# A change to a kernel

A Trainium2 kernel in raw Bass. Each change is traced through the code before it is run; then its result is given, and at the end why.

## The inputs

From the reference program:

~~~python
D_MODEL = 1024
BATCH = 1
SEQ = 256
DEPTH = 2
CHUNK = 64
Q_BLOCK = 128
ROPE_THETA = 10000.0
EPS = 1e-6
A_HEADS = 4
A_HEAD_DIM = 64
A_V_DIM = 2 * A_HEAD_DIM
B_HEADS = 8
B_KV_HEADS = 2
B_HEAD_DIM = 64
WINDOW = 128
WINDOW_CHUNKS = WINDOW // CHUNK
A_Q = A_HEADS * 2 * A_HEAD_DIM
A_K = A_HEADS * 2 * A_HEAD_DIM
A_V = A_HEADS * A_V_DIM
B_Q = B_HEADS * B_HEAD_DIM
B_K = B_KV_HEADS * B_HEAD_DIM
B_V = B_KV_HEADS * B_HEAD_DIM
L0_IN = A_Q + A_K + A_V + B_Q + B_K + B_V
L0_OUT = A_V + B_Q
L0_SPLIT = (A_Q, A_Q + A_K, A_Q + A_K + A_V, A_Q + A_K + A_V + B_Q,
            A_Q + A_K + A_V + B_Q + B_K)
C_HEADS = 16
C_Q_RANK = 256
C_KV_RANK = 128
C_NOPE = 64
C_ROPE = 32
C_V = 64
C_QK = C_NOPE + C_ROPE
C_IN = C_Q_RANK + C_KV_RANK + C_ROPE
C_OUT = C_HEADS * C_V
D_FF = 2816
N_EXPERTS = 8
TOP_K = 2
D_FF_EXPERT = 3584
kernel_name = "hybrid_diff_swa_mla_moe_trunk"
_drawn_inputs = setup_inputs
def setup_inputs(seed: int = 0) -> dict:
    key = jax.random.key(seed)
    ks = jax.random.split(key, 32)
    def w(k, shape, fan_in):
        return jax.random.normal(k, shape, jnp.float32) * fan_in ** -0.5
    def gain(k, n):
        return 1.0 + 0.05 * jax.random.normal(k, (n,), jnp.float32)
    return {
        "x": jax.random.normal(ks[0], (BATCH, SEQ, D_MODEL), jnp.float32),
        "l0_norm_attn": gain(ks[1], D_MODEL),
        "l0_w_in": w(ks[2], (D_MODEL, L0_IN), D_MODEL),
        "l0_a_q_norm": gain(ks[3], A_HEAD_DIM),
        "l0_a_k_norm": gain(ks[4], A_HEAD_DIM),
        "l0_a_lambda": 0.1 * jax.random.normal(ks[5], (4, A_HEAD_DIM), jnp.float32),
        "l0_a_subln": gain(ks[6], A_V_DIM),
        "l0_b_q_norm": gain(ks[7], B_HEAD_DIM),
        "l0_b_k_norm": gain(ks[8], B_HEAD_DIM),
        "l0_b_sinks": 0.5 * jax.random.normal(ks[9], (B_HEADS,), jnp.float32),
        "l0_w_out": w(ks[10], (L0_OUT, D_MODEL), L0_OUT),
        "l0_norm_ffn": gain(ks[11], D_MODEL),
        "l0_ffn_w_gu": w(ks[12], (D_MODEL, 2 * D_FF), D_MODEL),
        "l0_ffn_w_down": w(ks[13], (D_FF, D_MODEL), D_FF),
        "l1_norm_attn": gain(ks[14], D_MODEL),
        "l1_c_w_in": w(ks[15], (D_MODEL, C_IN), D_MODEL),
        "l1_c_q_lora_norm": gain(ks[16], C_Q_RANK),
        "l1_c_kv_lora_norm": gain(ks[17], C_KV_RANK),
        "l1_c_w_uq": w(ks[18], (C_Q_RANK, C_HEADS * C_QK), C_Q_RANK),
        "l1_c_w_ukv": w(ks[19], (C_KV_RANK, C_HEADS * (C_NOPE + C_V)), C_KV_RANK),
        "l1_c_q_norm": gain(ks[20], C_QK),
        "l1_c_k_norm": gain(ks[21], C_QK),
        "l1_c_w_out": w(ks[22], (C_OUT, D_MODEL), C_OUT),
        "l1_norm_ffn": gain(ks[23], D_MODEL),
        "l1_router": w(ks[24], (D_MODEL, N_EXPERTS), D_MODEL),
        "l1_exp_w_gu": w(ks[25], (N_EXPERTS, D_MODEL, 2 * D_FF_EXPERT), D_MODEL),
        "l1_exp_w_down": w(ks[26], (N_EXPERTS, D_FF_EXPERT, D_MODEL), D_FF_EXPERT),
    }
def setup_inputs(seed=0):
    import zlib
    import numpy as np
    out = dict(_drawn_inputs(seed))
    spreads = {}
    factors = {'l0_b_q_norm': 4.691,
     'l0_b_k_norm': 4.711,
     'l0_b_sinks': 8.0,
     'l1_c_q_lora_norm': 3.955,
     'l1_c_kv_lora_norm': 3.08,
     'l1_c_q_norm': 8.0,
     'l1_c_k_norm': 4.146}
    for name, (base, spread) in spreads.items():
        noise = np.random.default_rng([zlib.crc32(name.encode()), seed]).standard_normal(out[name].shape)
        drawn = base * np.exp(spread * noise) if base else spread * noise
        out[name] = __import__('jax').numpy.asarray(drawn.astype(out[name].dtype))
    for name, factor in factors.items():
        out[name] = (out[name] * factor).astype(out[name].dtype)
    return out
~~~

## The kernel

This version passes the check below. Parts that the changes do not touch are left out, as marked.

~~~python
import math
import numpy as np
import concourse.bass as bass
from concourse import mybir
from contextlib import ExitStack
P = 128
D = 1024
SEQ = 256
NT = SEQ // P
KC = D // P
CHUNK = 64
EPS = 1e-6
# ... lines 13 to 15 left out
ZB_Q, ZB_K, ZB_V = 1536, 2048, 2176
L0_IN = 2304
N_QK_A, N_QK_B = 16, 10
C_HEADS, C_NOPE, C_ROPE, C_V = 16, 64, 32, 64
# ... lines 20 to 23 left out
NE, FFE = 8, 3584
LAM_INIT = 0.8 - 0.6 * math.exp(-0.3 * 0)
NEG = -1.0e30
COLS = 512
RING = 6
SLOTS = 3
PIECE = 2048
# ... lines 31 to 54 left out
        for kind in ("ffn_g", "ffn_u"):
# ... lines 56 to 63 left out
GROUP = 32
# ... lines 65 to 74 left out
EXP = expert_order()
NU = len(EXP)
HOMES = 18
LATE_HOMES = 3
EARLY = ((3104, 3616, 5472, 5984), (768, 16928, 4288, 4960))
EARLY_USES = 4
PLACES = HOMES + len(EARLY)
# ... lines 82 to 84 left out
GROUPS_AT = (3, 2, 3, 3, 2, 3, 3, 2)
# ... lines 86 to 91 left out
    runs = []
# ... lines 93 to 98 left out
SLOT0 = [GROUP * sum(GROUPS_AT[:i]) for i in range(NE + 1)]
RUNS = ((0, 1), (1, 2), (2, 4), (4, 5), (5, 7), (7, 8))
BLOCK0 = (0, 128, 256, 384, 512, 608, SLOT0[NE])
# ... lines 102 to 104 left out
SPLIT_BLOCKS = len(BLOCK0) - 2
# ... lines 106 to 119 left out
def groups_before(p, i):
    if p == 0:
        return sum(GROUPS_AT[:i])
    return sum(GROUPS_AT) + NG * (NE * (p - 1) + i)
# ... lines 124 to 128 left out
def scatters_before(p, i):
    if p == 0:
        return 4 * sum(at < i for at in SCATTER_AT) + (4 if i > NE else 0)
    return 4 * len(SCATTER_AT) + 4 + 4 * (NE + 1) * (p - 1) + 4 * i
def loop_transfers(n):
    return NU // LOOP_HOMES, n // LOOP_HOMES + 1
STREAM = IN0 + OUT0 + FFN + IN1 + UKV + UQ + OUT1
FILL_LATE = {"AB": 3, "C": 0}
FILL = {"AB": (9, 3, 3, 3, 7), "C": (3, 3, 3, 3, 1)}
# ... lines 138 to 143 stand in the diff
U0 = len(STREAM)
SLAB_HOMES = 15
RING_FIRST = 2
HOME_OF = [14] + [(U0 - RING + i) % RING for i in range(RING_FIRST)]
HOME_OF += range(SLAB_HOMES, SLAB_HOMES + LATE_HOMES)
HOME_OF += [(U0 - RING + i) % RING for i in range(RING_FIRST, RING)]
for _i in range(SLOTS):
    HOME_OF += [RING + (U0 - SLOTS + _i) % SLOTS, RING + SLOTS + (U0 - SLOTS + _i) % SLOTS]
HOME_OF += [12, 13]
EARLY_HOME = SLAB_HOMES + LATE_HOMES
for _i in range(len(EARLY)):
    HOME_OF.insert(1 + RING_FIRST + LATE_HOMES + 2 + _i, EARLY_HOME + _i)
assert len(HOME_OF) == PLACES and len(set(HOME_OF)) == PLACES
KEPT = [q for q in range(PLACES) if HOME_OF[q] < EARLY_HOME]
ALL_ROUNDS = EARLY_USES * PLACES
LAST_EARLY = ALL_ROUNDS - PLACES + max(q for q in range(PLACES) if HOME_OF[q] >= EARLY_HOME)
def place(m):
    return m % PLACES if m < ALL_ROUNDS else KEPT[(m - ALL_ROUNDS) % HOMES]
def freed_by(m):
# ... lines 163 to 168 stand in the diff
        return (m // PLACES + 1) * (len(runs_of(EARLY[k - EARLY_HOME])) if k >= EARLY_HOME else 1)
    return EARLY_USES + 1 + (m - ALL_ROUNDS) // HOMES
LOOP_Q = [q for q in range(PLACES) if HOME_OF[q] < SLAB_HOMES][:LOOP_HOMES]
def first(pieces):
    return STREAM.index(pieces[0])
def piece_floats(piece):
    return PIECE if piece[0].startswith("ffn_d") else (piece[3] - piece[2]) * piece[4]
X_NORM0, X_MERGE0, X_NORM1 = 0, 4, 8
X_FFN = 12
X_NORM2 = X_FFN + NT * FFN_CHUNKS
X_LORA = X_NORM2 + 4
# ... lines 180 to 186 stand in the diff
def piece_halves(u):
    name, _, c0, c1, w = STREAM[u]
    n = piece_floats(STREAM[u])
    if name not in GAIN_AT and n == COLS:
        return (((0, n, None),),)
# ... lines 192 to 194 left out
    if c1 - c0 == 1:
        m = n // 2 if n == PIECE else n
# ... lines 197 to 205 left out
def build(nc, A):
# ... lines 207 to 209 left out
    with ctx:
        def sb(name, shape, dt=f32):
            return ctx.enter_context(nc.sbuf_tensor(name, shape, dt))
        def sem(name):
            return ctx.enter_context(nc.semaphore(name))
        sb("slab", [P, 15 * PIECE])
        arena = sb("arena", [P, 17696])
# ... lines 217 to 230 left out
        ident = sb("ident", [P, P])
# ... lines 232 to 255 left out
        def home(k):
            if k < SLAB_HOMES:
                return homes[:, k, :]
            o = 2048 + (k - SLAB_HOMES) * PIECE
            return arena2[:, o:o + PIECE]
# ... lines 261 to 283 left out
        qkT0 = arena2[:, 0:13 * SEQ].rearrange("p (s n) -> p s n", s=13)
        qT1 = arena2[:, 0:16 * SEQ].rearrange("p (s n) -> p s n", s=16)
        kT1 = arena2[:, 16 * SEQ:32 * SEQ].rearrange("p (s n) -> p s n", s=16)
        z1 = arena2[:, 16 * SEQ:16 * SEQ + NT * C_IN].rearrange("p (t n) -> p t n", t=NT)
        x_cols = arena3[:, 0:KC * SEQ].rearrange("p (c n) -> p c n", c=KC)
        logits_T = arena3[:, 2048:2048 + SEQ]
        idle = arena2[:, 0:COLS]
        onehot = home(SLAB_HOMES)[:, 0:NT * NE * CAP].rearrange("p (t e s) -> p t e s", t=NT, e=NE)
# ... lines 292 to 304 stand in the diff
        sq = arena3[:, 0:1024]
        k_sq = arena3[:, 0:1024]
        q_sq = arena2[:, 2560:4096]
        probs = arena3[:, 0:2048].rearrange("p (b s m n) -> p b s m n", b=2, s=2, m=2)
        probsT = tabs[:, 0:1024].rearrange("p (b m n) -> p b m n", b=2, m=4)
# ... lines 310 to 316 left out
        PS = ctx.enter_context(nc.psum_tensor("PS", [P, 8, COLS], f32))
        def bank(b):
            return PS[:, b, :]
        x_loaded = [sem(f"x_loaded{t}") for t in range(NT)]
        gains_loaded = sem("gains_loaded")
        idle_set = sem("idle_set")
        ident_loaded = sem("ident_loaded")
        early_loaded = sem("early_loaded")
# ... lines 325 to 330 stand in the diff
        used = sem("pieces_used")
        neg_half_set = sem("neg_half_set")
        tabs_built = sem("tabs_built")
        pool_step = sem("pool_step")
        dve_step = sem("dve_step")
# ... lines 336 to 381 left out
        onehot_ready = sem("onehot_ready")
        scat_transposed = sem("scat_transposed")
        scat_ready = sem("scat_ready")
# ... lines 385 to 388 left out
        home_loaded = [sem(f"home_loaded{i}") for i in range(PLACES)]
# ... lines 390 to 397 left out
        y_summed = sem("y_summed")
        y_odd = sem("y_odd")
        y_ready = sem("y_ready")
        scatT_ready = sem("scatT_ready")
        scattered = sem("scattered")
        scat_added = sem("scat_added")
        flag_ready = sem("flag_ready")
        order_ready = sem("order_ready")
        stored = sem("stored")
        block = ctx.enter_context(nc.Block())
        def per(value, e, step):
            return value if e is None else e * step + value
# ... lines 410 to 413 left out
        def _(sp):
            def load(u, src, n):
                if u >= RING:
                    sp.wait_ge(lo_ready, 2 * (u - RING + 1))
                sp.dma_start(ring[:, u % RING, 0:n], src).then_inc(ring_loaded[u % RING], 16)
            def fill(q, n, e):
                if HOME_OF[q] >= EARLY_HOME:
                    for j0, o, j1 in runs_of(EARLY[HOME_OF[q] - EARLY_HOME]):
                        sp.dma_start(arena[:, o:o + (j1 - j0) * COLS],
                                     A["expert_tiles"][e, n, :, j0 * COLS:j1 * COLS]).then_inc(home_loaded[q], 16)
                    return
                sp.dma_start(home(HOME_OF[q]), A["expert_tiles"][e, n]).then_inc(home_loaded[q], 16)
            for t in range(NT):
                sp.dma_start(x[:, t, :], A["x"][0, t * P:(t + 1) * P, :]).then_inc(x_loaded[t], 16)
# ... lines 428 to 430 left out
            def first_free(m):
                k = HOME_OF[m]
                if m == 0:
                    sp.wait_ge(used, first(FFN) + len(FFN))
                elif k >= EARLY_HOME:
                    sp.wait_ge(pv_done, 32)
                elif k >= SLAB_HOMES:
                    sp.wait_ge(scored, 16)
                elif k < RING:
                    sp.wait_ge(lo_ready, 2 * (U0 - (U0 - 1 - k) % RING))
                elif k < RING + 2 * SLOTS:
                    sp.wait_ge(used, U0 - (U0 - 1 - (k - RING)) % SLOTS)
                else:
                    sp.wait_ge(used, U0)
            def expert_at(i):
                return sp.value_load(ids_i[0:1, i:i + 1], min_val=0, max_val=NE - 1)
            def main_pass():
                e = 0
                for i in range(NE):
                    if i:
                        if i == 1:
                            sp.wait_ge(order_ready, 1)
                        e = expert_at(i)
                    for n in range(NU):
                        m = i * NU + n
                        if m < PLACES:
# ... lines 457 to 463 stand in the diff
                    for n in range(NU):
                        m = i * NU + n
# ... lines 466 to 480 stand in the diff
                    more_pass(p)
                    store(p)
                sp.wait_ge(stored, 64 * PASSES)
            sp.wait_ge(stored, 64)
        @block.gpsimd
        def _(pool):
# ... lines 487 to 491 left out
            for k, name in enumerate(("l0_a_q_norm", "l0_a_k_norm", "l0_b_q_norm", "l0_b_k_norm")):
                pool.dma_start(raw_gains[:, k, :], A[name].partition_broadcast(P)).then_inc(tab_in, 16)
            for t in range(NT):
                pool.dma_start(rope[:, t, :], A["rope"][t * P:(t + 1) * P, :]).then_inc(tab_in, 16)
            pool.dma_start(arena3[:, D + 256:D + 512],
                           A["l0_a_lambda"].rearrange("k d -> (k d)").partition_broadcast(P)).then_inc(tab_in, 16)
            pool.dma_start(subln[:, :], A["l0_a_subln"].partition_broadcast(P)).then_inc(early_loaded, 16)
            pool.dma_start(sinks[:, 0, :], A["l0_b_sinks"].partition_broadcast(P)).then_inc(early_loaded, 16)
            pool.dma_start(rw, A["router_cols"]).then_inc(early_loaded, 16)
            pool.dma_start(slot_of[:, :, :], A["slot_of"]).then_inc(early_loaded, 16)
# ... lines 502 to 535 left out
            pool.dma_start(raw_gains1[:, 0, :], A["l1_c_q_norm"].partition_broadcast(P)).then_inc(lora_loaded, 16)
            pool.dma_start(raw_gains1[:, 1, :], A["l1_c_k_norm"].partition_broadcast(P)).then_inc(lora_loaded, 16)
# ... lines 538 to 544 left out
            half = C_ROPE // 2
# ... lines 546 to 559 left out
            pool.dma_start(triu, A["triu"]).then_inc(moe_loaded, 16)
            pool.dma_start(iota, A["iota"]).then_inc(moe_loaded, 16)
            pool.dma_start(arena1[:, 384:448], A["tie"]).then_inc(moe_loaded, 16)
            pool.dma_start(arena1[:, 448:480], A["order"]).then_inc(moe_loaded, 16)
# ... lines 564 to 572 left out
        def _(a):
# ... lines 574 to 578 left out
            def split_piece(u, n):
                a.wait_ge(ring_loaded[u % RING], 16 * (u // RING + 1))
                if u >= SLOTS:
                    a.wait_ge(used, u - SLOTS + 1)
                halves = piece_halves(u)
                for half in halves:
                    for o0, o1, g in half:
                        hi, src = w_hi[:, u % SLOTS, o0:o1], ring[:, u % RING, o0:o1]
# ... lines 587 to 595 left out
            def after(u, task=None):
                if task is not None:
                    a.wait_ge(used, u + 1)
# ... lines 599 to 683 left out
            for i, (_, n, c0, c1, w) in enumerate(IN0):
                def task():
                    q = IN0_ORDER.index(n)
                    for t in range(NT):
                        if q == 0:
                            a.wait_ge(rstd_ready, R_NORM0 + t + 1)
                        dst, src = z[:, t, n * COLS:n * COLS + w], bank((4 + 2 * q + t) % 8)[:, 0:w]
                        if n * COLS == ZB_Q:
                            dst = dst.rearrange("p (s m d) -> p m s d", s=4, m=2)
                            src = src.rearrange("p (m s d) -> p m s d", s=4, m=2)
# ... lines 694 to 763 left out
            for t in range(NT):
                if t == 0:
                    a.wait_ge(first_tile, F_IN1)
                else:
                    a.wait_ge(used, first(IN1) + len(IN1))
# ... lines 769 to 781 left out
            for t in range(NT):
# ... lines 783 to 785 left out
                else:
                    a.wait_ge(used, first(UKV) + 1)
                kb = k1[:, t, :].rearrange("p (s n) -> p s n", n=C_QK)
                o = R_OFF[R_LORA + t]
                for n in range(4):
                    src = bank(4 * t + n).rearrange("p (s n) -> p s n", n=C_NOPE + C_V)
# ... lines 792 to 800 left out
            def query_copies(t):
# ... lines 802 to 804 left out
                else:
                    a.wait_ge(used, first(UQ) + len(UQ))
# ... lines 807 to 815 left out
            def last_values():
                vb = v1[:, 1, :].rearrange("p (s n) -> p s n", n=C_V)
                o = R_OFF[R_LORA + 1]
                for n in range(4):
                    src = bank(4 + n).rearrange("p (s n) -> p s n", n=C_NOPE + C_V)
# ... lines 821 to 848 left out
            for t in range(NT):
                o = R_OFF[R_NORM3 + t]
                a.wait_ge(rstd_ready, R_NORM3 + t + 1)
                a.activation(h[:, t, :], x[:, t, :], ACT.Copy, scale=stat[:, o:o + 1]).then_inc(h_ready, 1)
# ... lines 853 to 857 left out
            def copy_tokens(i0):
# ... lines 859 to 862 left out
                for q, b in enumerate(banks):
                    a.wait_ge(gathered, gathered_through(i0) - len(banks) + q + 1)
                    for j in range(per_bank):
                        c = per_bank * q + j
                        a.activation(xT[:, c, :], bank(b)[:, j * n:(j + 1) * n], ACT.Copy,
                                     scale=gains[:, G_MOE + c:G_MOE + c + 1]).then_inc(xT_ready, 1)
            def copy_tokens_loop(p, i, e=None):
                xT = tokens_in[:, 0:KC * CAP].rearrange("p (c n) -> p c n", c=KC)
                for b in range(2):
                    a.wait_ge(gathered, per(gathered_through(NE) + 2 * (NE * (p - 1) + i) + b + 1, e, 2))
                    for j in range(4):
                        c = 4 * b + j
                        a.activation(xT[:, c, :], bank(b)[:, j * CAP:(j + 1) * CAP], ACT.Copy,
                                     scale=gains[:, G_MOE + c:G_MOE + c + 1]).then_inc(xT_ready, 1)
# ... lines 877 to 889 stand in the diff
                a.activation(y_hi[0:n, :], y_blocks[b % 2][0:n, :], ACT.Copy, scale=slot_gates[0:n, b:b + 1])\
                    .then_inc(y_hi_ready, 1)
            def copy_scatters_loop(p):
                for b in range(4):
                    a.wait_ge(scat_transposed, 3 + 4 * (p - 1) + b + 1)
                    a.activation(scatT_all[0:CAP, 2 * b:2 * b + 2, :],
                                 bank(SCAT_BANKS[b])[0:CAP, :].rearrange("p (e n) -> p e n", e=2), ACT.Copy)\
                        .then_inc(scat_ready, 1)
            def expert(p, i, e, ng, last):
                ub = U0 + (NE * p + i) * NU
                gu_banks = GU_BANKS if p or i else GU_BANKS0
                gb = groups_before(p, i)
                sets_b = 4 * (gb - NE * p - i)
                def set_done(k, g, last):
                    if g < ng - 1:
                        a.wait_ge(set_summed, per(sets_b + (ng - 1) * k + g + 1, e, 4 * (NG - 1)))
                    else:
                        a.wait_ge(used, per(ub + last + 1, e, NU))
                if p == 0 and i in SCATTER_AT:
                    a.wait_ge(y_ready, 2 * gb)
                    split_results(SCATTER_AT[i])
                for k in range(SETS):
# ... lines 912 to 919 left out
                    if k == 0 and p:
                        a.wait_ge(scattered, per(scatters_before(p, i) + 4, e, 4))
                        a.wait_ge(scat_ready, SCATS + 4 * p)
                        a.activation(scatT[0:CAP, :], scatT_all[0:CAP, bass.ds(e, 1) if not isinstance(e, int) else
                                                                slice(e, e + 1), :]
                                     .rearrange("p e n -> p (e n)"), ACT.Copy).then_inc(scatT_ready, 1)
                for g in range(ng):
                    set_done(SETS, g, EXP.index(("gu", SETS, KC // 2 - 1)))
                    a.activation(gate[0:64, g, :], PS[64:P, gu_banks[SETS][g], :], ACT.Copy).then_inc(odd_copied, 1)
                for g in range(ng):
                    a.wait_ge(set3_added, per(gb + g + 1, e, NG))
# ... lines 931 to 936 left out
                for g in range(ng):
                    if g < ng - 1:
                        a.wait_ge(y_summed, per(gb - NE * p - i + g + 1, e, NG - 1))
                    else:
                        a.wait_ge(used, per(ub + NU, e, NU))
                    a.activation(gate[64:P, g, :], PS[64:P, 3 + g, :], ACT.Copy).then_inc(y_odd, 1)
# ... lines 943 to 948 stand in the diff
                for p in range(1, PASSES):
                    copy_tokens_loop(p, 0)
                    copy_scatters_loop(p)
                    with a.Fori(0, NE - 1) as e:
                        expert(p, 0, e, NG, False)
                    expert(p, 0, NE - 1, NG, True)
        @block.vector
        def _(v):
# ... lines 957 to 961 left out
            def split_part(u, k):
                halves = piece_halves(u)
                v.wait_ge(hi_ready, 2 * u + (k + 1 if len(halves) == 2 else 2))
                for o0, o1, g in halves[k]:
                    lo, src = w_lo[:, u % SLOTS, o0:o1], ring[:, u % RING, o0:o1]
# ... lines 967 to 980 left out
            def after(u, task=None):
                if task is not None:
                    v.wait_ge(used, u + 1)
                    task()
                split_ahead(u)
            def split_bank(i, dst, hi, src):
                v.wait_ge(hi_split, i + 1)
                v.tensor_tensor(dst, src, hi.bitcast(f32), ALU.subtract).then_inc(lo_split, 1)
# ... lines 989 to 999 left out
            def mean_square(r, inv, cols=None):
                s = stat[:, R_OFF[r]:R_OFF[r] + R_COLS[r]]
                v.tensor_scalar(s, s, inv, EPS, ALU.mult, ALU.add).then_inc(ms_ready, 1)
# ... lines 1003 to 1018 left out
            def attention(s0, kind, ahead, i0):
                def front(i):
# ... lines 1021 to 1026 left out
                    v.wait_ge(scored, s0 // 2 + i + 1)
# ... lines 1028 to 1044 left out
                def back(i):
# ... lines 1046 to 1049 left out
                    v.wait_ge(exp_done, s0 + 2 * i + 2)
                    if kind == "C":
                        v.tensor_reduce(fields[:, 2], probs[:, i % 2, :, :, 0:nk].rearrange("p s m n -> p m s n"),
                                        AX.X, ALU.add).then_inc(probs_summed, 1)
# ... lines 1054 to 1059 left out
                    else:
# ... lines 1061 to 1066 left out
                        for s in range(2):
                            p0, p1 = probs[:, i % 2, s, 0, 0:nk], probs[:, i % 2, s, 1, 0:nk]
                            v.scalar_tensor_tensor(out=p0, in0=p1, scalar=sm[:, 28 + s:29 + s], in1=p0,
                                                   op0=ALU.mult, op1=ALU.add).then_inc(probs_ready, 1)
# ... lines 1071 to 1278 left out
            half = C_ROPE // 2
            def key_sums(t):
# ... lines 1281 to 1285 left out
                v.tensor_scalar(s, s, k_rope[:, t, 64:65], 1.0 / C_QK, ALU.add, ALU.mult).then_inc(ms_ready, 1)
# ... lines 1287 to 1294 left out
            def values(t):
                vb = v1[:, t, :].rearrange("p (s n) -> p s n", n=C_V)
                o = R_OFF[R_LORA + t]
                for n in range(4):
                    src = bank(4 * t + n).rearrange("p (s n) -> p s n", n=C_NOPE + C_V)
# ... lines 1300 to 1349 left out
            v.tensor_copy(logits_T, bank(4)[:, 0:SEQ]).then_inc(logits_out, 1)
# ... lines 1351 to 1372 left out
            def add_scattered(n, b, e=None):
                v.wait_ge(scattered, per(n + 1, e, 4))
                xs = x[:, n % 2, n % 4 // 2 * COLS:(n % 4 // 2 + 1) * COLS]
                v.tensor_tensor(xs, xs, bank(b), ALU.add).then_inc(scat_added, 1)
            sorted_slot, sorted_gates = rt[:, 440:456], rt[:, 456:472]
            ranks, cnt, over, ids = rt[:, 472:479], rt[:, 480:488], rt[:, 488:496], rt[:, 496:504]
            def mark_slots(i0, i1, slots):
                n = GROUP * GROUPS_AT[i0]
                for t in range(NT):
                    v.tensor_tensor(packed[:, t, SLOT0[i0]:SLOT0[i1]].rearrange("p (e s) -> p e s", s=n),
                                    bc(iota[:, 0:n], 1, i1 - i0),
                                    bc(slots[:, 8 * t + i0:8 * t + i1], 2, n), ALU.is_equal)\
# ... lines 1385 to 1392 stand in the diff
                n = BLOCK0[last + 1] - BLOCK0[last]
                for r, b0, b1 in ((P, 0, last), (n, last, last + 1)):
                    by_expert = PS[0:r, 7, NE * b0:NE * b1].rearrange("p (b e) -> p b e", e=NE)
                    link(v.tensor_tensor(by_expert, by_expert, slot_of[0:r, b0:b1, :], ALU.mult))
                    v.tensor_reduce(slot_gates[0:r, b0:b1], by_expert, AX.X, ALU.add).then_inc(slot_gated, 1)
                v.wait_ge(slot_gated, 2)
            def split_results(b, nth):
                n = BLOCK0[b + 1] - BLOCK0[b]
                y = y_blocks[b % 2][0:n, :]
# ... lines 1402 to 1405 left out
            def mark_slots_loop(p):
                for t in range(NT):
                    v.tensor_tensor(onehot[:, t, :, :], bc(iota[:, 0:CAP], 1, NE),
                                    bc(sorted_slot[:, 8 * t:8 * t + NE], 2, CAP), ALU.is_equal)\
                        .then_inc(onehot_ready, 1)
                v.wait_ge(onehot_ready, MARKS + NT + 4 * (p - 1) + 2)
                for t in range(NT):
                    v.tensor_tensor(onehot_gated[:, t, :, :], onehot[:, t, 0:NE, :],
                                    bc(sorted_gates[:, 8 * t:8 * t + 8], 2, CAP), ALU.mult).then_inc(onehot_ready, 1)
# ... lines 1415 to 1454 left out
            def mark_later_slots():
                v.wait_ge(used, U0 + LAST_EARLY + 1)
                for run in RUNS[2:]:
                    mark_slots(*run, sorted_slot)
                v.wait_ge(onehot_ready, MARKS)
# ... lines 1460 to 1466 left out
            def silu_second(gu_banks, k, g):
                for j in range(2):
                    half, c = act_exp[64 * j:64 * (j + 1), g, :], slice(256 * j, 256 * (j + 1))
# ... lines 1470 to 1472 left out
            def expert(p, i, e, ng):
                gb = groups_before(p, i)
                hb, ab = 4 * gb, X_ACT + 4 * gb
                gu_banks = GU_BANKS if p or i else GU_BANKS0
                def turn(k, g, n):
                    v.wait_ge(act_ready, per(ab + ng * k + g + 1, e, 4 * NG))
                    v.transpose(act_T[k % 2][:, g, 0:n], act_exp[:, g, 0:n]).then_inc(aT_ready, 1)
                def turned(k):
                    if p or i or k:
                        v.wait_ge(aT_ready, per(4 * gb + ng * k, e, 4 * NG))
                if p == 0 and i in SCATTER_AT:
                    split_results(SCATTER_AT[i], list(SCATTER_AT).index(i))
                for k in range(SETS):
# ... lines 1486 to 1488 left out
                    for g in range(ng + 2):
                        if g < ng:
                            v.wait_ge(gate_ready, per(hb + ng * k + g + 1, e, 4 * NG))
                            silu_first(gu_banks, k, g)
                        if 0 < g <= ng:
                            v.wait_ge(half_silu, per(hb + ng * k + g, e, 4 * NG))
# ... lines 1495 to 1502 left out
                for g in range(ng):
                    v.wait_ge(odd_copied, per(gb + g + 1, e, NG))
# ... lines 1505 to 1507 left out
                for g in range(ng + 2):
                    if g < ng:
                        v.wait_ge(gate_ready, per(hb + ng * SETS + g + 1, e, 4 * NG))
                        b = gu_banks[SETS][g]
                        v.scalar_tensor_tensor(out=PS[GROUP:64, b, :], in0=PS[0:GROUP, b, :], scalar=1.0,
                                               in1=gate[0:GROUP, g, :], op0=ALU.add, op1=ALU.mult)\
                            .then_inc(half_silu, 1)
                    if 0 < g <= ng:
                        v.wait_ge(half_silu, per(hb + ng * SETS + g, e, 4 * NG))
                        for j in range(4):
                            c = slice(P * j, P * (j + 1))
                            ins = v.scalar_tensor_tensor(out=act_exp[GROUP * j:GROUP * (j + 1), g - 1, 0:P],
                                                         in0=PS[GROUP:64, gu_banks[SETS][g - 1], c], scalar=0.5,
                                                         in1=gate[GROUP:64, g - 1, c], op0=ALU.mult, op1=ALU.mult)
# ... lines 1522 to 1527 stand in the diff
                            v.wait_ge(y_odd, per(gb + g + 1, e, NG))
                        b, o = (0, GROUP * g) if p else block_of(SLOT0[i] + GROUP * g)
                        r = GROUP * n
                        v.tensor_tensor(y_blocks[b % 2][o:o + GROUP, n * COLS:(n + 1) * COLS],
                                        gate[64 + r:64 + r + GROUP, g, :], PS[r:r + GROUP, 3 + g, :], ALU.add)\
                            .then_inc(y_ready, 1)
            def add_last(p):
                for q in range(4):
# ... lines 1536 to 1542 stand in the diff
                    v.wait_ge(stored, 64 * p)
                    if p == 1:
                        v.memset(scatT[0:CAP, :], 0.0)
                    v.memset(y_exp, 0.0).then_inc(y_ready, 1)
                    if p == 1:
                        v.tensor_tensor(sorted_te, sorted_te, bc(caps, 1, NT), ALU.subtract).then_inc(router_step, 1)
                    else:
                        v.tensor_scalar(sorted_slot, sorted_slot, -float(CAP), None, ALU.add).then_inc(router_step, 1)
# ... lines 1551 to 1557 left out
        def _(pe):
# ... lines 1559 to 1576 left out
            def project(pieces, bank_of, ready):
                u0 = first(pieces)
                for i, (_, n, c0, c1, w) in enumerate(pieces):
# ... lines 1580 to 1582 left out
                    ins.then_inc(used, 1)
# ... lines 1584 to 1594 left out
            def attention(s0, kind, pieces, i0, between=None):
                m0, u0 = s0 // 4, first(pieces)
                def scores(i):
                    t = i // 4
                    nk = P * (t + 1)
                    if i >= 2:
                        pe.wait_ge(exp_done, s0 + 2 * i - 2)
# ... lines 1602 to 1613 left out
                def transposes(i):
# ... lines 1615 to 1618 left out
                    else:
                        pe.wait_ge(exp_done, s0 + i + 1)
                    if i >= 2:
                        pe.wait_ge(probsT_ready, s0 + i - 1)
# ... lines 1623 to 1628 left out
                def values(i):
                    t, p = i // 8, i % 8
                    pe.wait_ge(probsT_ready, s0 + i + 1)
# ... lines 1632 to 1704 left out
            for t in range(NT):
                pe.wait_ge(qk_normed, 3 + t)
                for g in range(4):
                    for j in range(4 * g, min(4 * g + 4, 13)):
                        if j < 8:
                            src = z[:, t, j * P:(j + 1) * P]
                        else:
                            src = z[:, t, ZB_Q + (j - 8) * P:ZB_Q + (j - 7) * P]
# ... lines 1713 to 1809 left out
            for t in range(NT):
# ... lines 1811 to 1821 left out
                ins.then_inc((first_tile, used)[t], 1)
            for t in range(NT):
                pe.wait_ge((v_copied, v_ready)[t], 1)
                for n in range(len(UQ)):
# ... lines 1826 to 1832 left out
                    if t:
                        ins.then_inc(used, 1)
# ... lines 1835 to 1889 left out
            sel, sorted_gates = rt[:, 192:208], rt[:, 456:472]
# ... lines 1891 to 1921 left out
            def scatter(weights, y, n, banks, halves=(0, 1)):
                for half in halves:
                    for t in range(NT):
                        pe.matmul(bank(banks[2 * half + t]), weights[t][0:n, :],
                                  y[0:n, half * COLS:(half + 1) * COLS], start=True, stop=True).then_inc(scattered, 1)
            def scatter_split(b, banks):
                n = BLOCK0[b + 1] - BLOCK0[b]
                parts = (y_hi, y_lo[b % 2])
                for half in range(2):
                    for t in range(NT):
                        for k, y in enumerate(parts):
                            ins = pe.matmul(bank(banks[2 * half + t]),
                                            scat_blocks[b][0:n, t * P:(t + 1) * P],
                                            y[0:n, half * COLS:(half + 1) * COLS], start=k == 0, stop=k == 1)
                        ins.then_inc(scattered, 1)
            def transpose_scatters():
                pe.wait_ge(onehot_ready, MARKS + NT)
                for b in range(6):
                    s0, s1 = BLOCK0[b], BLOCK0[b + 1]
# ... lines 1941 to 1947 stand in the diff
                    s0, s1 = BLOCK0[b], BLOCK0[b + 1]
                    for t in range(NT):
                        ins = pe.matmul(PS[0:s1 - s0, 7, NE * b:NE * (b + 1)], packed[:, t, s0:s1],
                                        sorted_gates[:, 8 * t:8 * t + NE], start=t == 0, stop=t == NT - 1)
                ins.then_inc(gates_out, 1)
            def transpose_scatters_loop(p):
                pe.wait_ge(onehot_ready, MARKS + NT + 4 * p)
                for b in range(4):
# ... lines 1956 to 1959 left out
                    ins.then_inc(scat_transposed, 1)
            def tokens_T(k, m, j, g):
                b = 2 * m + j
                return act_T[k % 2][:, g, GROUP * b:GROUP * (b + 1)]
            def expert(p, i, e, ng, last):
                gb, sb_ = groups_before(p, i), scatters_before(p, i)
                ab = X_ACT + 4 * gb
                gu_banks = GU_BANKS if p or i else GU_BANKS0
                if p:
                    width, o = CAP, 0
                else:
# ... lines 1971 to 1977 stand in the diff
                        elif p == 0 and c == 0:
                            pe.wait_ge(xT_ready, KC * sum(i0 <= i for i0 in GATHERS))
                        elif c == 0:
                            pe.wait_ge(xT_ready, per(KC * (len(GATHERS) + NE * (p - 1) + i + 1), e, KC))
                    if kind == "gu" and k == 1 and c == 0 and p == 0 and i == 0:
# ... lines 1983 to 1989 stand in the diff
                            pe.wait_ge(scat_ready, SCATS)
                    if p == 0:
                        q = place(i * NU + n)
                        pe.wait_ge(home_loaded[q], 16 * main_transfers(i * NU + n))
                    else:
                        q = LOOP_Q[n % LOOP_HOMES]
                        every, so_far = loop_transfers(n)
                        pe.wait_ge(home_loaded[q], per(16 * (MAIN_LANDED[q] + every * NE * (p - 1) + so_far), e, 16 * every))
                    k_home = HOME_OF[q]
                    for g in range(ng):
                        if kind == "gu":
                            if c == 0:
# ... lines 2002 to 2008 left out
                                if before is not None:
                                    pe.wait_ge(act_ready, per(ab + before, e, 4 * NG))
# ... lines 2011 to 2018 left out
                        else:
                            if c == 0:
                                pe.wait_ge(aT_ready, per(4 * gb + ng * k + g + 1, e, 4 * NG))
# ... lines 2022 to 2025 left out
                            if end and g < ng - 1:
                                ins.then_inc(y_summed, 1)
                    ins.then_inc(used, 1)
                    if kind == "gu" and k == 0 and c == KC - 1:
                        if p:
                            pe.wait_ge(y_ready, per(p + 2 * gb, e, 2 * NG))
                            pe.wait_ge(scatT_ready, per(1 + NE * (p - 1), e, 1))
                            scatter([scatT[:, 0:P], scatT[:, P:2 * P]], y_exp, CAP, ADD_BANKS)
                        elif i in SCATTER_AT:
                            pe.wait_ge(y_lo_ready, list(SCATTER_AT).index(i) + 1)
                            scatter_split(SCATTER_AT[i], ADD_BANKS)
# ... lines 2037 to 2042 stand in the diff
                            pe.wait_ge(onehot_ready, MARKS if i else 2 * NT)
                            gather(i + 1)
                        elif p and not last:
                            pe.wait_ge(act_ready, per(ab + ng * (SETS + 1), e, 4 * NG))
                            gather_loop(e + 1)
            token_clock(3, 2)
            pe.wait_ge(onehot_ready, 2)
# ... lines 2050 to 2066 stand in the diff
                    with pe.Fori(0, NE - 1) as e:
                        expert(p, 0, e, NG, False)
                    expert(p, 0, NE - 1, NG, True)
                    pe.wait_ge(y_ready, p + 2 * groups_before(p + 1, 0))
                    pe.wait_ge(scatT_ready, 1 + NE * p)
                    scatter([scatT[:, 0:P], scatT[:, P:2 * P]], y_exp, CAP, LAST_BANKS)
# ... lines 2073 to 2077 left out
def dense_tiles(inputs):
    src = {"w_in0": "l0_w_in", "w_out0": "l0_w_out", "w_in1": "l1_c_w_in", "w_uq": "l1_c_w_uq", "w_ukv": "l1_c_w_ukv",
           "w_out1": "l1_c_w_out", "ffn_g": "l0_ffn_w_gu", "ffn_u": "l0_ffn_w_gu", "ffn_d": "l0_ffn_w_down"}
    tiles = np.zeros((U0, P, PIECE), np.float32)
# ... lines 2082 to 2109 left out
def expert_tiles(gu, down):
    tiles = np.empty((NE, NU, P, PIECE), np.float32)
    halves = gu.reshape(NE, KC, P, 2, FFE)
    for n, (kind, k, c) in enumerate(EXP):
# ... lines 2114 to 2127 left out
def kernel(**inputs):
# ... lines 2129 to 2131 left out
    arrays, A = {}, {}
# ... lines 2133 to 2138 left out
    data["expert_tiles"] = expert_tiles(np.asarray(inputs["l1_exp_w_gu"]), np.asarray(inputs["l1_exp_w_down"]))
    for name, arr in data.items():
        arrays[f"in_{name}"] = arr
        A[name] = nc.dram_tensor(f"in_{name}", arr.shape, mybir.dt.from_np(arr.dtype), kind="ExternalInput").ap()
    A["out"] = nc.dram_tensor("out_0", data["x"].shape, mybir.dt.float32, kind="ExternalOutput").ap()
# ... lines 2144 to 2146 left out
~~~

## The check

Each version is built for the chip and then run in the instruction-level simulator with its race detector on. The run must end, and the outputs must be finite and agree with the reference within bounds. A version can fail by a data race, a semaphore race, a deadlock, NaN or inf, wrong values, a read of memory that it has not written, or a refusal by the build. The simulator fills memory that was never written with NaN and refuses most reads of bytes that still belong to an earlier tile.

## Change 1, to the kernel above

~~~diff
--- before.py
+++ after.py
@@ -138,6 +138,7 @@
 SCAT_BANKS = (3, 4, 5, 7)
 ADD_BANKS = (3, 4, 5, 7)
 LAST_BANKS = (0, 1, 2, 6)
+OUT_BANKS = (2, 5, 6, 7)
 SLAB = 16512
 HI_AHEAD = (3, 4, 6)
 LO_AHEAD = (5, 6)
@@ -163,6 +164,8 @@
     if m < ALL_ROUNDS:
         return m - PLACES
     return ALL_ROUNDS - PLACES + KEPT[m - ALL_ROUNDS] if m < ALL_ROUNDS + HOMES else m - HOMES
+def adds_before(p, i):
+    return scatters_before(p, i) - (4 if p else 0)
 def main_transfers(m):
     if m < ALL_ROUNDS:
         k = HOME_OF[m % PLACES]
@@ -180,7 +183,7 @@
 X_MERGE1 = X_LORA + 2
 X_NORM3 = X_MERGE1 + 4
 X_ACT = NT * FFN_CHUNKS
-MAIN_LANDED = [main_transfers(max(m for m in range(NE * NU) if place(m) == q)) for q in range(PLACES)]
+MAIN_LANDED = [main_transfers(max(m for m in range(NE * NU - 1) if place(m) == q)) for q in range(PLACES)]
 F_OUT0, F_UP, F_FFN, F_IN1, F_UKV, F_UQ, F_OUT1 = 1, 2, 3, 6, 7, 8, 9
 GAIN_AT = {"ffn_g": KC, "ffn_u": KC, "w_in1": 2 * KC, "w_uq": 4 * KC, "w_ukv": 4 * KC + 2}
 G_MOE, N_GAINS = 3 * KC, 4 * KC + 3
@@ -292,13 +295,14 @@
         scatT_all = home(SLAB_HOMES + 2).rearrange("p (e n) -> p e n", e=NE)
         scatT = arena[:, 17440:17696]
         packed = arena[:, 4128:4128 + NT * SLOT0[NE]].rearrange("p (t s) -> p t s", t=NT)
-        last_gated = arena[:, 8288:8416].rearrange("p (t s) -> p t s", t=NT)
+        last_gated = arena[:, 3872:4128].rearrange("p (t s) -> p t s", t=NT)
         scat_blocks = [rounded(f"scat{b}", 256, o) for b, o in enumerate((1024, 17184, 3872, 16928, 17440))]
         y_exp = arena[:, 7264:8288]
         y_blocks = (y_exp, arena[:, 5472:6496])
         act_exp = arena3[:, 1536:2304].rearrange("p (g n) -> p g n", g=NG)
         gate = arena3[:, 0:1536].rearrange("p (g n) -> p g n", g=NG)
         last_weights = (triu, ones)
+        y_last = y_blocks[SPLIT_BLOCKS % 2][:, 0:COLS]
         raw_gains = arena3[:, D:D + 4 * HD].rearrange("p (k d) -> p k d", k=4)
         raw_lam = arena3[:, D + 256:D + 512].rearrange("p (k d) -> p k d", k=4)
         raw_gains1 = arena3[:, D + 512:D + 704].rearrange("p (k d) -> p k d", k=2)
@@ -325,6 +329,9 @@
         tab_in = sem("tab_in")
         lora_loaded = sem("lora_loaded")
         moe_loaded = sem("moe_loaded")
+        last_loaded = [sem(f"last_loaded{i}") for i in range(2)]
+        out_by_act = sem("out_by_act")
+        out_by_dve = sem("out_by_dve")
         ring_loaded = [sem(f"ring_loaded{i}") for i in range(RING)]
         hi_ready = sem("hi_ready")
         lo_ready = sem("lo_ready")
@@ -457,7 +464,13 @@
                             first_free(m)
                         else:
                             sp.wait_ge(used, U0 + freed_by(m) + 1)
-                        fill(place(m), n, e)
+                        if m < NE * NU - 1:
+                            fill(place(m), n, e)
+                        else:
+                            for j in range(2):
+                                c = slice(j * PIECE // 2, (j + 1) * PIECE // 2)
+                                sp.dma_start(home(HOME_OF[place(m)])[:, c], A["expert_tiles"][e, n, :, c])\
+                                    .then_inc(last_loaded[j], 16)
             def more_pass(p):
                 for i in range(NE):
                     e = expert_at(i) if i else 0
@@ -466,15 +479,19 @@
                         if m >= LOOP_HOMES:
                             sp.wait_ge(used, U0 + p * NE * NU + m - LOOP_HOMES + 1)
                         fill(LOOP_Q[m % LOOP_HOMES], n, e)
+            def store_first():
+                for t in range(NT):
+                    sp.wait_ge(out_by_dve, t + 1)
+                    sp.dma_start(A["out"][0, t * P:(t + 1) * P, 0:COLS], x[:, t, 0:COLS]).then_inc(stored, 16)
             def store(p):
                 for q in range(4):
                     t, c = q % 2, slice(q // 2 * COLS, (q // 2 + 1) * COLS)
-                    sp.wait_ge(scat_added, scatters_before(p + 1, 0) - 3 + q)
+                    sp.wait_ge(scat_added, adds_before(p + 1, 0) - 3 + q)
                     sp.dma_start(A["out"][0, t * P:(t + 1) * P, c], x[:, t, c]).then_inc(stored, 16)
             main_pass()
             sp.wait_ge(flag_ready, 1)
             most = sp.value_load(nmax_i[0:1, 0:1], min_val=0, max_val=SEQ)
-            store(0)
+            store_first()
             with sp.If(most > 0):
                 for p in range(1, PASSES):
                     sp.wait_ge(stored, 64 * p)
@@ -877,13 +894,13 @@
             def copy_scatters():
                 for b in range(SPLIT_BLOCKS):
                     if b % 2 == 0:
-                        a.wait_ge(scat_transposed, b // 2 + 1)
+                        a.wait_ge(scat_transposed, b // 2 + 1 if b != 2 else 3)
                     n, o = BLOCK0[b + 1] - BLOCK0[b], 256 * (b % 2)
                     a.activation(scat_blocks[b][0:n, :], bank(3 + b // 2)[0:n, o:o + 256], ACT.Copy)\
                         .then_inc(scat_ready, 1)
                 for t in range(NT):
                     o = 256 + P * t
-                    a.activation(last_weights[t][0:64, :], bank(5)[0:64, o:o + P], ACT.Copy).then_inc(scat_ready, 1)
+                    a.activation(last_weights[t], bank(5)[:, o:o + P], ACT.Copy).then_inc(scat_ready, 1)
             def split_results(b):
                 n = BLOCK0[b + 1] - BLOCK0[b]
                 a.wait_ge(slot_gated, 2)
@@ -943,6 +960,11 @@
             copy_tokens(0)
             for i in range(NE):
                 expert(0, i, None, GROUPS_AT[i], i == NE - 1)
+            for t in range(NT):
+                a.wait_ge(scattered, scatters_before(1, 0) - 4 + 2 * t + 2)
+                a.activation(x[:, t, COLS:D], bank(OUT_BANKS[2 + t]), ACT.Copy).then_inc(out_by_act, 1)
+                a.wait_ge(out_by_act, t + 1)
+                a.dma_start(A["out"][0, t * P:(t + 1) * P, COLS:D], x[:, t, COLS:D]).then_inc(stored, 16)
             a.wait_ge(flag_ready, 1)
             most = a.value_load(nmax_i[0:1, 0:1], min_val=0, max_val=SEQ)
             with a.If(most > 0):
@@ -1385,8 +1407,11 @@
                         .then_inc(onehot_ready, 1)
             def gate_last_slots():
                 for t in range(NT):
-                    v.tensor_scalar(last_gated[:, t, :], packed[:, t, SLOT0[NE - 1]:SLOT0[NE]],
-                                    sorted_gates[:, 8 * t + NE - 1:8 * t + NE], None, ALU.mult).then_inc(onehot_ready, 1)
+                    for h_ in range(2):
+                        ins = v.tensor_scalar(last_gated[:, t, :].rearrange("p (g h s) -> p g h s", g=2, h=2)[:, :, h_, :],
+                                              packed[:, t, SLOT0[NE - 1]:SLOT0[NE]].rearrange("p (g s) -> p g s", g=2),
+                                              sorted_gates[:, 8 * t + NE - 1:8 * t + NE], None, ALU.mult)
+                    ins.then_inc(onehot_ready, 1)
             def gates_by_slot():
                 v.wait_ge(gates_out, 1)
                 last = SPLIT_BLOCKS - 1
@@ -1522,6 +1547,12 @@
                         ins.then_inc(act_ready, 1)
                     if g > 1:
                         turn(SETS, g - 2, P)
+                if p == 0 and i == NE - 1:
+                    for g in range(ng):
+                        v.wait_ge(y_odd, gb + g + 1)
+                        v.tensor_tensor(y_last[64 * g:64 * (g + 1), :], gate[64:P, g, :], PS[0:64, 3 + g, :], ALU.add)\
+                            .then_inc(y_ready, 2)
+                    return
                 for n in range(2):
                     for g in range(ng):
                         if n == 0:
@@ -1536,7 +1567,9 @@
                     add_scattered(scatters_before(p + 1, 0) - 4 + q, LAST_BANKS[q])
             for i in range(NE):
                 expert(0, i, None, GROUPS_AT[i])
-            add_last(0)
+            for t in range(NT):
+                v.wait_ge(scattered, scatters_before(1, 0) - 4 + 2 * t + 1)
+                v.tensor_copy(x[:, t, 0:COLS], bank(OUT_BANKS[t])).then_inc(out_by_dve, 1)
             most = v.value_load(nmax_i[0:1, 0:1], min_val=0, max_val=SEQ)
             with v.If(most > 0):
                 for p in range(1, PASSES):
@@ -1941,7 +1974,8 @@
                     for t in range(NT):
                         o = 256 * (b % 2) + P * t
                         src = packed[:, t, s0:s1] if b < SPLIT_BLOCKS else last_gated[:, t, :]
-                        ins = pe.transpose(bank(3 + b // 2)[0:s1 - s0, o:o + P], src, ident[:, :])
+                        r = s1 - s0 if b < SPLIT_BLOCKS else P
+                        ins = pe.transpose(bank(3 + b // 2)[0:r, o:o + P], src, ident[:, :])
                     if b % 2:
                         ins.then_inc(scat_transposed, 1)
                 for b in range(SPLIT_BLOCKS):
@@ -1971,7 +2005,20 @@
                     i0, i1 = GATHERS[gather_of(i)]
                     width, o = SLOT0[i1] - SLOT0[i0], SLOT0[i] - SLOT0[i0]
                 xT = tokens_in[:, 0:KC * width].rearrange("p (c n) -> p c n", c=KC)
+                def last_piece(n, w):
+                    for j in range(2):
+                        pe.wait_ge(last_loaded[j], 16)
+                        for g in range(ng):
+                            for q in (2 * j, 2 * j + 1):
+                                ins = pe.matmul(PS[GROUP * q:GROUP * (q + 1), 3 + g, :], tokens_T(EXP[n][1], EXP[n][2], q // 2, g),
+                                                w[:, q * COLS:(q + 1) * COLS], start=False, stop=True)
+                            if j and g < ng - 1:
+                                ins.then_inc(y_summed, 1)
+                    ins.then_inc(used, 1)
                 for n, (kind, k, c) in enumerate(EXP):
+                    if p == 0 and i == NE - 1 and n == NU - 1:
+                        last_piece(n, home(HOME_OF[place(i * NU + n)]))
+                        continue
                     if kind == "gu" and k == 0:
                         if p == 0 and i == 0:
                             pe.wait_ge(xT_ready, c + 1)
@@ -1983,7 +2030,7 @@
                         pe.wait_ge(order_ready, 1)
                     if kind == "d" and c == 0:
                         if k == 0 and p:
-                            pe.wait_ge(scat_added, per(sb_ + 4, e, 4))
+                            pe.wait_ge(scat_added, per(adds_before(p, i) + 4, e, 4))
                         elif k == 0 and i in SCATTER_AT:
                             pe.wait_ge(scat_added, sb_ + 4)
                         elif k == 0 and i == TURN_AT:
@@ -2037,6 +2084,9 @@
                         elif i == TURN_AT:
                             pe.wait_ge(y_ready, 2 * gb)
                             transpose_scatters()
+                    if kind == "d" and k == 1 and p == 0 and i == NE - 1:
+                        pe.matmul(bank(OUT_BANKS[c]), ident[:, :], x[:, c % 2, c // 2 * COLS:(c // 2 + 1) * COLS],
+                                  start=True, stop=False)
                     if kind == "d" and k == SETS - 1 and c == CHUNKS_DN - 2:
                         if p == 0 and i in GATHER_AT:
                             pe.wait_ge(act_ready, ab + ng * (SETS + 1))
@@ -2050,17 +2100,24 @@
             gather(0)
             for i in range(NE):
                 expert(0, i, None, GROUPS_AT[i], i == NE - 1)
-            for w in (COLS, SEQ):
-                pe.matmul(bank(7)[:, 0:w], ident[:, :], packed[:, 0, 0:w], start=True, stop=True)
-            for half in range(2):
-                pe.wait_ge(y_ready, 2 * groups_before(1, 0) - (0 if half else GROUPS_AT[-1]))
-                scatter(last_weights, y_blocks[SPLIT_BLOCKS % 2], BLOCK0[-1] - BLOCK0[-2], LAST_BANKS, (half,))
+            for g in range(GROUPS_AT[-1]):
+                if g:
+                    pe.matmul(bank(0), ident[:, :], packed[:, 0, 0:COLS], start=True, stop=True)
+                pe.wait_ge(y_ready, 2 * (groups_before(1, 0) - GROUPS_AT[-1] + g + 1))
+                for t in range(NT):
+                    for half in range(2):
+                        r = slice(64 * g + GROUP * half, 64 * g + GROUP * (half + 1))
+                        ins = pe.matmul(bank(OUT_BANKS[2 * half + t]), last_weights[t][r, :], y_last[r, :],
+                                        start=False, stop=g == GROUPS_AT[-1] - 1)
+                        if g == GROUPS_AT[-1] - 1:
+                            ins.then_inc(scattered, 1)
             pe.wait_ge(flag_ready, 1)
             most = pe.value_load(nmax_i[0:1, 0:1], min_val=0, max_val=SEQ)
             with pe.If(most > 0):
                 for p in range(1, PASSES):
                     pe.wait_ge(onehot_ready, MARKS + NT + 4 * (p - 1) + 2)
-                    pe.wait_ge(scat_added, scatters_before(p, 0))
+                    if p > 1:
+                        pe.wait_ge(scat_added, adds_before(p, 0))
                     gather_loop(0)
                     transpose_scatters_loop(p)
                     pe.wait_ge(scat_ready, SCATS + 4 * p)
~~~

### Trace

1. The hunks in order.
   - `OUT_BANKS = (2, 5, 6, 7)` is new.
   - `adds_before` is new: `scatters_before` less 4 for p ≥ 1.
   - `MAIN_LANDED` leaves out transfer NE*NU-1.
   - `last_gated` moves to arena 3872:4128, 128 columns per t. `y_last` is arena 5472:5984.
   - Semaphores `last_loaded[2]`, `out_by_act` and `out_by_dve` are new.
   - SP loads the last piece in two halves, and `store_first` writes the left half of the output.
   - `copy_scatters` waits 3 at b = 2, and the last weights take 128 rows.
   - ACT copies banks 6 and 7 to x and stores them.
   - DVE: `gate_last_slots` writes each slot twice, the last expert writes `y_last` with an increment of 2, and two copies replace `add_last(0)`.
   - PE: 128-row transposes, `last_piece`, identity matmuls of x, a 32-row scatter, and changed `scat_added` waits.

2. Slots. `GROUPS_AT` sums to 21, so `SLOT0` is 0, 96, 160, 256, 352, 416, 512, 608, 672. Expert 7 has two groups and owns 608:672, which is block 5 alone; SPLIT_BLOCKS is 5. `last_gated` column 64g+32h+s holds slot (g, s) for h = 0 and 1, so all 128 columns are written. The transpose puts them on 128 rows of bank 5, columns 256:512. Block 4 uses columns 0:256 of that bank. No row of `last_weights` is left unwritten.

3. Does the new home of `last_gated` collide? `scat_blocks[2]` is also 3872:4128, and ACT writes it while PE may still read `last_gated` for b = 5. `scat_transposed` rises after b = 1, 3 and 5, and ACT at b = 2 now waits 3, past both reads. PE waits for no ACT copy between those transposes in the printed lines, so no cycle forms. Early home 0 also covers 3616:4128. `mark_later_slots` waits `used` at U0 + LAST_EARLY + 1 before marking the packed columns that `gate_last_slots` reads. The call to the latter is left out; it can give right data only after those marks.

4. Two tensor_scalars precede one increment in `gate_last_slots`. The Trainium skill's VectorE queue is strict FIFO, so the second's completion covers the first. The count stays NT.

5. Last load. SP sends columns 0:1024 to `last_loaded[0]` and 1024:2048 to `last_loaded[1]`. `last_piece` waits 16 on each, and j = 0 reads q = 0, 1 while j = 1 reads q = 2, 3, exactly those halves. Each semaphore takes one transfer, so 16 means landed. The home's `home_loaded` is one transfer short, and `MAIN_LANDED` excludes that m. The free wait on `used` still stands ahead of both transfers.

6. `last_piece` counts. For j = 1, g = 0 `y_summed` rises once; `used` rises after g = 1. ACT waits `y_summed` for g = 0 and `used` at ub + NU for g = 1. The `aT_ready` wait belongs to c = 0 of the set, and this is a later piece. Bank 3 gets q = 0, 1, then q = 2, 3 after bank 4's first pair, all before the increment. These counts match.

7. `y_last`. For g = 0, rows 0:64 are `gate[64:P, 0]` plus `PS[0:64, 3]`: rows 0:32 are output half 0 (q0+q2), rows 32:64 half 1 (q1+q3). g = 1 fills rows 64:128. Only one SBUF input and one PSUM input are used. `y_ready` is 38 before, then 40 and 42; PE waits 2*(21-2+g+1), which is 40 and 42. Is an increment of 2 allowed? The Trainium skill's overview says compute semaphores step by 1. `v.wait_ge(hi_ready, 2 * u + (k + 1 if len(halves) == 2 else 2))` expects 2 from a piece with one half, which suggests such a step on ACT, though its line is left out. A small doubt over the builder remains.

8. Final scatter. g = 0: rows 0:32 go to banks 2 and 5, rows 32:64 to 6 and 7. g = 1: rows 64:96 go to 2 and 5, rows 96:128 to 6 and 7. Each bank is therefore written from two row tiles, and the Trainium skill's PSUM page warns that such writes collide when concurrent. Between them stands `pe.matmul(bank(0), ident[:, :], ...)`, which occupies all 128 rows, followed by the `y_ready` wait. Within one g, the two row tiles go to different banks. Before g = 0 the neighbour is `last_piece`, with full rows into banks 3 and 4. Starts at 0/32/64/96 are legal row tiles by the TensorE page.

9. Is bank 0 free for the dummy? Any set's results there were consumed by DVE before the last transpose, and PE has waited on `aT_ready` for that set. That closes it.

10. Seeds. At d, k = 1, pieces c = 0..3, assuming four per full set, put x[:, c%2, c//2 half] into `OUT_BANKS[c]`. The scatter targets `2 * half + t`: the same map. x must be final: block 4 is the last split block, and PE waits `scat_added` at `sb_ + 4` at d, k = 0, c = 0 for each i in `SCATTER_AT`, ahead of k = 1. That wait also frees banks 5 and 7 of `ADD_BANKS`. `start=True, stop=False` sets the written bits over the whole bank, and the later `start=False` adds.

11. Do banks 2, 6 and 7 stay untouched from that seed to the end? Expert 7 has ng = 2, so y takes banks 3 and 4 and frees 5. The gate/up sets use `GU_BANKS[k][0:2]`, whose values and piece order are left out. If a later set took 2, 6 or 7, its start would wipe the seed; if an earlier one were still being read there, a race would follow. The printed lines give no clash. Moving the dummy from 7 to 0, and choosing a set of banks that is not the old `LAST_BANKS`, though 2 and 6 are in both, shows only that the assignment changed. This stays open.

12. Output. `scattered` rises in the order t0h0, t0h1, t1h0, t1h1. DVE waits base + 2t + 1 for banks 2 and 5; ACT waits base + 2t + 2 for 6 and 7. These are final in each case. x is overwritten only after PE's scatter, hence after its identity reads. SP waits `out_by_dve` and ACT waits `out_by_act` before each store. Four stores give 64.

13. Later passes. `adds_before(1, 0)` is 20, the adds actually made. After p = 1, expert 0, it is 24. At p = 1 PE skips the `scat_added` wait, yet waits on `onehot_ready`, which DVE raises only after `v.wait_ge(stored, 64 * p)`. That wait covers both engines' copies, so reuse of banks 5 and 7 is ordered. DVE's adds into ACT's half are ordered likewise.

14. `a.activation(last_weights[t], ...)` passes the whole object. `pool.dma_start(triu, ...)` already treats triu so; the definition of `ones` is left out. All 128 rows of both are now overwritten, where 64 were before, and no later printed read of either as constants appears.

15. Weighing. No printed line yields a fault. The riskiest new access is the long-lived seed in banks 2, 5, 6 and 7. The `scat_added` wait closes its start, and the unseen gate/up bank table bears on the rest. The row-tile hazard closes at the bank 0 matmul. The forecast is a pass, with a clobbered seed (wrong values or a bank race) as the main alternative.

Verdict before the run: it passes the check (chance of passing: 77 in 100).

### Result

The version failed with a data race.

~~~text
PsumBankConflict: PSUM bank conflict (core 0): PE WRITE(PS) and the earlier PE WRITE(PS) both use PSUM bank 2, partitions 0-31, and nothing orders them: the earlier instruction is PE instruction #5605 and engine PE is only synchronized with PE instructions through #5604. PSUM collision: two Tensor Engine matmuls from different row tiles (stationary operands at SBUF partitions 0 and 64, tiling mode 32x128) write the same PSUM bank quadrant (partitions 0-127 and 0-127) without ordering. The PE array runs different row tiles of one tiling mode concurrently; on trn2 this is NRT error 1004 (PSUM_COLLISION) at 4 or more fp32 columns per matmul and silently wrong sums at 1-2 columns.
Prior Instruction I-17085 :  PE Matmult wait:S[y_ready]>=40 out=[dt.float32@PS_set+1024:[[4096, 128], [1, 512]]] in=[dt.float32@arena_set+5472:[[17696, 32], [1, 512]], dt.float32@arena_set+1312:[[17696, 32], [1, 128]]] start_tensor_calc=False stop_tensor_calc=False tile_size=(32, 128) tile_position=(0, 0) 
Current Instruction I-17091 :  PE Matmult wait:S[y_ready]>=42 out=[dt.float32@PS_set+1024:[[4096, 128], [1, 512]]] in=[dt.float32@arena_set+1138016:[[17696, 32], [1, 512]], dt.float32@arena_set+1133856:[[17696, 32], [1, 128]]] start_tensor_calc=False stop_tensor_calc=True tile_size=(32, 128) tile_position=(64, 0)  update:S[scattered]++1
~~~

## Trying a fix

The two writes into bank 2 (PS+1024) are the t = 0, half = 0 matmuls of g = 0 and g = 1. Arena addresses 5472 and 1138016 differ by 64 rows of 17696, so their 32x128 row tiles start at partitions 0 and 64. Step 8 of the trace took the `bank(0)` matmul and the `y_ready` wait for an order. Queue order does not order row tiles, and `y_ready` 42 carries knowledge of PE only through #5604, while the g = 0 write is #5605. The change's per-g scatter set this off. Banks 5, 6 and 7 have the same slip: rows 0 and 64, then rows 32 and 96 twice. PE must wait on the completion of all four g = 0 matmuls. `scattered` cannot count them without shifting its consumers, so a separate semaphore serves.

~~~diff
--- before.py
+++ after.py
@@ -333,4 +333,5 @@
         out_by_act = sem("out_by_act")
         out_by_dve = sem("out_by_dve")
+        first_scattered = sem("first_scattered")
         ring_loaded = [sem(f"ring_loaded{i}") for i in range(RING)]
         hi_ready = sem("hi_ready")
@@ -2104,4 +2105,5 @@
                 if g:
                     pe.matmul(bank(0), ident[:, :], packed[:, 0, 0:COLS], start=True, stop=True)
+                    pe.wait_ge(first_scattered, 2 * NT * g)
                 pe.wait_ge(y_ready, 2 * (groups_before(1, 0) - GROUPS_AT[-1] + g + 1))
                 for t in range(NT):
@@ -2110,6 +2112,5 @@
                         ins = pe.matmul(bank(OUT_BANKS[2 * half + t]), last_weights[t][r, :], y_last[r, :],
                                         start=False, stop=g == GROUPS_AT[-1] - 1)
-                        if g == GROUPS_AT[-1] - 1:
-                            ins.then_inc(scattered, 1)
+                        ins.then_inc(scattered if g == GROUPS_AT[-1] - 1 else first_scattered, 1)
             pe.wait_ge(flag_ready, 1)
             most = pe.value_load(nmax_i[0:1, 0:1], min_val=0, max_val=SEQ)
~~~

Each g = 0 matmul raises the new semaphore once, and PE waits for 4 before g = 1, so all four banks are ordered between their row tiles. Those matmuls depend on nothing later, so no cycle forms, and `scattered` keeps its four counts. One more semaphore is needed. What remains open is a seed wiped by a left-out gate/up bank choice, or an output fault behind the conflict. A pass is likely. Chance of passing: 83 in 100.

The patched version passed the check.

The run confirms that completion of the four g = 0 matmuls orders the two row tiles in all four banks; the patched version was not run on a chip. The patch cures the fault and keeps the change whole, the bank 0 matmul included. The first g = 1 matmul now waits for all four g = 0 matmuls, not only for its own bank's.

## Why change 1 failed

The deciding rule is the one that step 8 cited: different row tiles may not write one bank at the same time, and software must synchronize them. Before the change each of `LAST_BANKS` took one final matmul, with rows from 0, so in that final scatter no bank met a second row tile.

On a chip, concurrent writes would do harm; whether this pair could overlap behind the full-row matmul was not run.

The trace in hindsight. Step 8 found the exact place: each bank "written from two row tiles". It then closed the hazard on the matmul that "occupies all 128 rows, followed by the `y_ready` wait". It assumed without a rule that a full-row matmul separates two row tiles, and that the wait covers the first scatter.

The printed lines support neither. g = 0 ends with no `then_inc`, since only `if g == GROUPS_AT[-1] - 1` increments `scattered`. The last `y_ready` count comes from DVE adding `gate[64:P, g, :]` and `PS[0:64, 3 + g, :]`, never from `OUT_BANKS`. Step 15 repeated the false closure, so its "No printed line yields a fault" is false too.

Step 7's doubt over an increment of 2 is settled: the build accepted it, the message shows the run reaching both `y_ready` matmuls, and the patched version keeps it. Step 11's open question about a clobbered seed is likewise settled, for the simulator only, by that version's pass.

To carry over. When two matmuls with fewer than 128 contraction rows, in one tiling mode, start at different partitions but write one PSUM bank quadrant, accumulating or not, look for a completion increment on the earlier one, or on a matmul after it, and a wait for it, direct or through a chain, or for an explicit drain, before the later one. An unsignalled full-row matmul between them, or a wait on unrelated data, does not show that order.
